# A change to a kernel

A Trainium2 kernel in raw Bass. Each change is traced through the code before it is run; then its result is given, and at the end why.

## The inputs

From the reference program:

~~~python
D_MODEL = 1024
BATCH = 1
SEQ = 512
DEPTH = 1
HEAD_DIM = 64
FOX_HEADS = 8
SB_HEADS = 4
POOL_GROUPS = 4
POOL_WINDOWS = (2, 4, 8, 16)
POOL_GROUP_DIM = 64
FOX_W = FOX_HEADS * HEAD_DIM
SB_W = SB_HEADS * HEAD_DIM
POOL_W = POOL_GROUPS * POOL_GROUP_DIM
D_MIX = FOX_W + POOL_W + SB_W
Q_BLOCK = 128
EPS = 1e-6
NEG = -1e30
IN_SPLITS = (
    FOX_W, FOX_W, FOX_W, FOX_W,
    FOX_HEADS,
    POOL_W, POOL_W,
    SB_W, SB_W, SB_W, SB_W,
)
D_IN = sum(IN_SPLITS)
PLE_DIM = 256
MIX_WIDTH = D_MODEL
ATTN_WIDTH = MIX_WIDTH // 2
CONV_WIDTH = MIX_WIDTH - ATTN_WIDTH
V_DIM = 64
NOPE_DIM = 64
ROPE_DIM = 32
N_ATTN_HEADS = ATTN_WIDTH // V_DIM
Q_RANK = D_MODEL // 4
KV_RANK = D_MODEL // 4
N_CONV_GROUPS = 8
CONV_K = 3
IN_COLS = Q_RANK + KV_RANK + ROPE_DIM + 3 * CONV_WIDTH
D_FF = ((8 * D_MODEL // 3 + 255) // 256) * 256
ROPE_THETA = 10000.0
_drawn_inputs = setup_inputs
def setup_inputs(seed=0):
    out = dict(first_inputs(seed))
    for name, value in second_inputs(seed + 1).items():
        if name != "x":
            out[name + "_2"] = value
    return out
def setup_inputs(seed=0):
    import zlib
    import numpy as np
    out = dict(_drawn_inputs(seed))
    spreads = {}
    factors = {'norm_g': 3.305,
     'q_norm_g': 31.107,
     'k_norm_g': 28.742,
     'pool_scale': 21.964,
     'ple_norm_2': 121.162,
     'mix_pre_norm_2': 8.0,
     'q_norm_2': 8.0,
     'kv_norm_2': 8.0,
     'attn_group_norm_2': 64.0,
     'conv_group_norm_2': 64.0,
     'mix_post_norm_2': 61.913,
     'ffn_pre_norm_2': 45.378,
     'ffn_post_norm_2': 63.124}
    for name, (base, spread) in spreads.items():
        noise = np.random.default_rng([zlib.crc32(name.encode()), seed]).standard_normal(out[name].shape)
        drawn = base * np.exp(spread * noise) if base else spread * noise
        out[name] = __import__('jax').numpy.asarray(drawn.astype(out[name].dtype))
    for name, factor in factors.items():
        out[name] = (out[name] * factor).astype(out[name].dtype)
    return out
~~~

## The kernel

This version passes the check below. Parts that the changes do not touch are left out, as marked.

~~~python
from contextlib import ExitStack
import numpy as np
import concourse.bass as bass
from concourse import mybir
P = 128
F32 = mybir.dt.float32
F32R = mybir.dt.float32r
BF16 = mybir.dt.bfloat16
I32 = mybir.dt.int32
ALU = mybir.AluOpType
ACT = mybir.ActivationFunctionType
AX_X = mybir.AxisListType.X
LOG_EXP = "natural_log_exp_and_others"
S, D = 512, 1024
T = S // P
KD = D // P
HD = 64
FOX_H, SB_H, MLA_H = 8, 4, 8
ROPE, HALF = 32, 16
QK2 = HD + ROPE
# ... lines 21 to 29 left out
Q_RING = 4
WINDOWS = (2, 4, 8, 16)
KERNEL = 3
# ... lines 33 to 35 left out
CW = 1024
# ... lines 37 to 45 left out
CH, NCH = {}, 0
for _name, _n in CHUNKS:
    CH[_name] = NCH
    NCH += _n
SHARED = CH["ple"]
# ... lines 51 to 60 left out
def psum_tiles():
    tiles = {}
# ... lines 63 to 103 left out
    for j in range(4):
        for i, name in enumerate(("c", "xv", "b")):
            tiles[name, j] = (n % 8, "dve", CH["conv"] + 3 * j + i)
            n += 1
        for i in range(4 if j == 1 else 0):
# ... lines 109 to 125 stand in the diff
    for t, g in OUT2_ORDER:
        tiles["out2a", t, g] = (((5, 7), (0, 1), (2, 3), (4, 6))[t][g], "dve",
                                CH["out2a"] + 2 * g + 1 if t == T - 1 else None)
        if (t, g) == (0, 1):
# ... lines 130 to 155 left out
def tile_counts(tiles):
    full, drained, before, out = 0, {"act": 0, "dve": 0, "dve_last": 0}, {}, {}
    for key, (bank, drainer, chunk) in tiles.items():
        if chunk is None:
            full += 1
        drained[drainer] += 1
        own = (drainer, drained[drainer])
        out[key] = (bank, ("tile", full) if chunk is None else ("chunk", chunk + 1), before.get(bank), own)
        before[bank] = own
    return out
def hybrid_kernel(nc, x_d, w_d, cols_d, pos_d, wpool_d, pt_d, gains_d, out_d):
    tiles = tile_counts(psum_tiles())
    with ExitStack() as ctx:
        def sb(name, shape, dt=F32):
            return ctx.enter_context(nc.sbuf_tensor(name, shape, dt))
        def sem(name):
            return ctx.enter_context(nc.semaphore(name))
        x_at = (nc.sbuf_base + 31) // 32 * 32
        x = sb("x", [P, T, D])
        h = sb("h", [P, 2, D])
        aT_hi = sb("aT_hi", [P, KD, S], F32R)
        aT_lo = sb("aT_lo", [P, KD, S], F32R)
# ... lines 178 to 184 stand in the diff
        g_col3 = sb("g_col3", [P, KD])
        R = sb("R", [P, S])
        PT = sb("PT", [P, 2, T, S])
        sp_sum = sb("sp_sum", [P, 2, 3, P])
        neg_tri_r = sb("neg_tri_r", [P, P], F32R)
        neg_one_r = sb("neg_one_r", [P, P], F32R)
        arena_at = nc.sbuf_base
        arena = sb("arena", [P, 19488])
        sp_parts = nc.alloc_sbuf_tensor_at("sp_parts", [P, 2, SP_SUMS + 3 * P], F32R, offset=arena_at)
        q_parts = nc.alloc_sbuf_tensor_at("q_parts", [P, FOX_H, S], F32R, offset=arena_at + 4 * 11296)
# ... lines 195 to 200 stand in the diff
        ident_b = sb("ident_b", [P, P], BF16)
        mask_le = sb("mask_le", [P, P], BF16)
        mask_lt = sb("mask_lt", [P, P], BF16)
        neg_tri = sb("neg_tri", [P, P])
# ... lines 205 to 210 left out
        cs = sb("cs", [P, 2, T, HALF])
# ... lines 212 to 217 left out
        PTf = PT[:, :, :, :].rearrange("p a b c -> p (a b c)")
        def view(base, at, *shape):
            v = base[:, at:at + int(np.prod(shape))]
            if len(shape) == 2:
                v = v.rearrange("p (a b) -> p a b", b=shape[1])
            elif len(shape) == 3:
                v = v.rearrange("p (a b c) -> p a b c", b=shape[1], c=shape[2])
            return v
        def ar(at, *shape):
            return view(arena, at, *shape)
# ... lines 228 to 235 left out
        sq_tmp = view(PTf, 0, 2, S)
        xp = view(PTf, 1024, 3, S + PAD)
        pooled = view(PTf, 2608, 2, S)
        lf = view(PTf, 3632, 3, T * FOX_H)
        cum = ar(0, S)[0:FOX_H]
        pt_of = [PT[:, 0, :, :], PT[:, 1, :, :]]
        sp = [PT[:, 0, :, :], ar(11296, T, S)]
        az = [PT[:, 1, :, :], ar(13344, T, S)]
        ea = [ar(15392, T, S), ar(17440, T, S)]
        y = ar(0, 4, S)
        u = ar(2048, 2, S + KERNEL - 1)
# ... lines 247 to 254 stand in the diff
        rope_t = view(PTf, 0, 4, MLA_H * HALF)
        y2 = [ar(5124 + t * D, D) for t in range(T - 1)] + [ar(18440, D)]
        act = ar(0, NF, S)
        sg_t = ar(11264, 2, S)
        emb = ar(12288, T, D)
        pe_raw = ar(2048, 2, S)
        post_t = view(PTf, 1024, 2, D)
        gate_t = view(PTf, 3072, 2, S)
# ... lines 263 to 268 left out
        g_col3_in, g_post_in = sem("g_col3_in"), sem("g_post_in")
        pt_in = sem("pt_in")
# ... lines 271 to 282 left out
        drained = {"act": sem("drained_act"), "dve": sem("drained_dve"), "dve_last": sem("drained_dve_last")}
# ... lines 284 to 291 left out
        sines = sem("sines")
# ... lines 293 to 299 left out
        mix_hi, mix_lo = sem("mix_hi"), sem("mix_lo")
        x_new = sem("x_new")
        lat_scaled, roped, conv_c, conv_y, sq_y = (sem("lat_scaled"), sem("roped"), sem("conv_c"), sem("conv_y"),
                                                   sem("sq_y"))
        sqs_made = sem("sqs_made")
        group_rsqrt, y2_made = sem("group_rsqrt"), sem("y2_made")
        ffn_scaled, ffn_gate, ffn_act = sem("ffn_scaled"), sem("ffn_gate"), sem("ffn_act")
# ... lines 307 to 312 stand in the diff
        def tbank(key):
            return bank[tiles[key][0]]
        out_tiles = [(g, t, slice(0, S), ("pgate", g, t)) for g in range(2) for t in range(T)][:-1]
# ... lines 316 to 347 left out
        def _(pool):
# ... lines 349 to 379 left out
            def split(c, s, shared, first=False, skipped=0, own=0, parts=2):
                r = s % RAW
                if not shared:
# ... lines 383 to 385 left out
                    pool.sem_inc(slot_free, 1)
# ... lines 387 to 389 left out
                else:
                    pool.wait_ge(hi_shared, c + (1 - SHARED - own))
                width = CW // parts
# ... lines 393 to 397 left out
            def splits(a, b, shared, skipped=0, own=0, parts=2):
                while (a % SLOTS or a < SLOTS) and a < b:
                    if a < RAW:
                        split_halves(a, a)
                    else:
                        split(a, a % SLOTS, shared, first=(a < SLOTS), skipped=skipped, own=own, parts=parts)
                    a += 1
                    if a == SLOTS:
                        masks()
                if b - a >= SLOTS:
                    with pool.Fori(a // SLOTS, b // SLOTS) as i:
                        for s in range(SLOTS):
                            split(i * SLOTS + s, s, shared, skipped=skipped, own=own, parts=parts)
# ... lines 411 to 417 stand in the diff
            splits(GATE_HI[0], GATE_HI[1], True, own=GATE_HI[0] - CH["pgate"])
            splits(GATE_HI[1], NCH, False, skipped=CH["pgate"] - SHARED + GATE_HI[1] - GATE_HI[0])
        @block.tensor
        def _(pe):
            mm = nc.tensor.matmul
            def bank_free(key):
                before = tiles[key][2]
                if before is not None:
                    pe.wait_ge(drained[before[0]], before[1])
# ... lines 427 to 435 left out
            def weights_moving(keys, chunks, width, k0=0, rows=0, ready=None, late=None, before_last=None):
# ... lines 437 to 455 left out
                for n in range(whole):
                    parts = chunk(chunks[n][0])
# ... lines 458 to 488 left out
            def left_row():
                base = split_tiles[0]
                split_tiles[0] += 2 * T
                return lambda t: pe.wait_ge(mix_lo, base + 2 * (t + 1))
            def left_ready(n=2 * T):
                split_tiles[0] += n
                pe.wait_ge(mix_lo, split_tiles[0])
# ... lines 496 to 599 left out
            for i in range(2):
                pe.wait_ge(pooled_made, i + 1)
                bank_free(("y", i))
                mm(tbank(("y", i))[:, :], wpool[:, i, :], pooled[:, i, :], start=True, stop=True).then_inc(tile_full, 1)
# ... lines 604 to 606 left out
            def softmax_attention(base, heads, score_, v_, beside, first=None, tail=None, tail_first=False):
                steps = heads * T
                def scores(m):
                    i, qb = m // T, m % T
# ... lines 611 to 616 left out
                    kw = (qb + 1) * P
                    score_(out[:, 0:kw], i, qb, kw)
                    mm(out[:, qb * P:kw], ident_b[:, :], mask_le[:, :], start=False, stop=True).then_inc(scored, 1)
                def turn_probs(m):
                    qb = m % T
# ... lines 622 to 628 left out
                def values(i0):
# ... lines 630 to 633 left out
                    for kb in range(T):
                        for i in (i0, i0 + 1):
                            r0 = (i % 2) * HD
                            last = mm(bank[6][r0:r0 + HD, kb * P:S], v_[:, kb, i * HD:(i + 1) * HD],
                                      pt_of[i % 2][:, kb, kb * P:S], start=(kb == 0), stop=(kb == T - 1),
                                      skip_group_check=True)
                    last.then_inc(pv_done, 2)
                for m in range(steps + LAG + 1):
# ... lines 642 to 655 stand in the diff
                key = (("sq", 0), ("sq", 1), ("sk", 0), ("sk", 1))[m // KD]
                n = m % KD
                k = SK_LAST[n] if key == ("sk", 1) else n
                hi, lo = chunk(CH["sq"] + m // KD)
                if n == 0:
                    bank_free(key)
                last = three(tbank(key)[:, :], hi[:, k * P:(k + 1) * P], lo[:, k * P:(k + 1) * P], aT_hi[:, k, :],
                             aT_lo[:, k, :], start=(n == 0), stop=(n == KD - 1))
# ... lines 664 to 684 left out
            pe.wait_ge(drained["dve"], tiles["y", 1][3][1])
# ... lines 686 to 701 left out
            pe.wait_ge(drained["dve"], tiles["sk", 1][3][1])
# ... lines 703 to 715 left out
            def rest(i):
                def add(kb, c0, weights, at, width, stop=False):
# ... lines 718 to 728 left out
                add(0, 2 * P, neg_one_r, SP_SUMS + P, 2 * P, True).then_inc(rest_full, 1)
                add(1, P, neg_tri_r, SP_AT[1], 3 * P)
                add(1, 2 * P, neg_one_r, SP_AT[2], P)
                add(1, 3 * P, neg_one_r, SP_SUMS, P, True).then_inc(rest_full, 1)
                add(3, 3 * P, neg_tri_r, SP_AT[3], P, True).then_inc(rest_full, 1)
                add(2, 2 * P, neg_tri_r, SP_AT[2], 2 * P)
                add(2, 3 * P, neg_one_r, SP_AT[3], P, True).then_inc(rest_full, 1)
            def sb_values(pair):
                heads = (2 * pair, 2 * pair + 1)
                pe.wait_ge(a_made, (heads[1] + 1) * T)
                if pair == 0:
                    pe.wait_ge(drained["dve"], tiles["out1a", 2][3][1])
# ... lines 741 to 892 left out
            for t in range(T):
                bank_free(("uv", t))
                at = slice(t * P, (t + 1) * P)
                for k in range(2):
# ... lines 897 to 902 stand in the diff
                g, t, kk = m // 16, m // 4 % 4, m % 4
                key = ("out2c", g, t)
                hi, lo = chunk(CH["out2c"] + 2 * g + kk // 2)
# ... lines 906 to 926 left out
            def out2a_tail(j):
                if j == 0:
                    left_ready(3)
# ... lines 930 to 938 stand in the diff
            for k in range(3):
                out2a_block(1, 0, k)
            out2a_block(0, 1, 2)
            left_ready(1)
            pe.wait_ge(pv_drained, (FOX_H + MLA_H) // 2)
# ... lines 944 to 983 left out
            def ffn_first():
                for b in range(3):
                    pe.wait_ge(drained["act"], tiles["ple", b % 2, 2 + b // 2][3][1])
# ... lines 987 to 998 left out
                pe.wait_ge(drained["act"], tiles["ple", 1, 3][3][1])
# ... lines 1000 to 1131 left out
        def _(act_):
            A = nc.scalar.activation
            steps, rsq, order, sq = [0], [0], [0], [0]
            junk = PTf[:, 3072:4096]
            def own(ins):
                steps[0] += 1
                ins.then_inc(act_step, 1)
                act_.wait_ge(act_step, steps[0])
            def drain(key, ins):
                order[0] += 1
                assert tiles[key][3] == ("act", order[0]), key
                ins.then_inc(drained["act"], 1)
            def copy(out, in_, scale=1.0):
                return A(out, in_, ACT.Copy, scale=scale)
            def rsqrt(at):
                rsq[0] += 1
                act_.wait_ge(ms_made, rsq[0])
                own(A(stat[:, 2, at], stat[:, 1, at], ACT.Ln))
                A(stat[:, 2, at], stat[:, 2, at], ACT.Exp, scale=-0.5).then_inc(rs_made, 1)
# ... lines 1151 to 1156 left out
            def split_hi(out, in_, scale=1.0):
                copy(out, in_, scale).then_inc(mix_hi, 1)
# ... lines 1159 to 1164 left out
            act_.dma_start(g_row[:, :], gains_d[0, 0, :].rearrange("(k p) -> k p", p=P)).then_inc(g_col_in, 16)
# ... lines 1166 to 1188 left out
            def qk_rows(name, base):
                for t in range(T):
                    if base and t == 0:
                        act_.wait_ge(tile_full, tiles["qT", FOX_H // 2 - 1][1][1])
                    full(act_, (name, t))
                    copy(qk_raw[:, t, :], tbank((name, t))[:, :], stat[:, 3, t:t + 1]).then_inc(act_step, 1)
                    steps[0] += 1
                    n = base + t
                    if n >= 2:
                        act_.wait_ge(qk_reduced, n - 1)
                    A(sq_tmp[:, n % 2, :], tbank((name, t))[:, :], ACT.Square, scale=stat[:, 3, t:t + 1])\
                        .then_inc(qk_squared, 1)
# ... lines 1201 to 1211 stand in the diff
                    for n, r in enumerate((slice(0, HD), slice(HD, P))):
                        copy(dst[r, 2 * i + n, :], tbank((name, i))[r, :], scale[r]).then_inc(made, 1)
# ... lines 1214 to 1220 stand in the diff
            for t in range(T):
                full(act_, ("fv", t))
                drain(("fv", t), copy(fv[:, t, :], tbank(("fv", t))[:, :], stat[:, 3, t:t + 1]))
            heads_hi("qT", q_parts, col("gq"), q_hi)
            qk_rows("fk", T)
            rsqrt(slice(16, 48))
            for t in range(T):
                full(act_, ("sf", t))
                drain(("sf", t), copy(sf[:, t, :], tbank(("sf", t))[:, 0:SF_W], stat[:, 3, t:t + 1]))
            act_.wait_ge(lf_abs, 1)
            own(A(lf[:, 1, :], lf[:, 1, :], ACT.Exp, scale=-1.0))
            A(lf[:, 1, :], lf[:, 1, :], ACT.Ln, bias=1.0).then_inc(lf_exp, 1)
            act_.wait_ge(angles, 1)
            A(cs[:, 0, :, :], cs[:, 0, :, :], ACT.Sin).then_inc(sines, 1)
            A(cs[:, 1, :, :], cs[:, 1, :, :], ACT.Sin).then_inc(sines, 1)
# ... lines 1236 to 1250 left out
            for n in range(2):
# ... lines 1252 to 1254 left out
                first = slice(n, Q_RING, 2)
# ... lines 1256 to 1265 left out
            def softmax_attention(base, heads, pair_out, beside, behind=None):
                steps_ = heads * T
                for m in range(steps_ + 3):
                    if beside is not None:
                        beside(m)
                    if m < steps_:
                        n = base + m
                        kw = (m % T + 1) * P
                        act_.wait_ge(maxed, n + 1)
                        if m >= 4:
                            act_.wait_ge(turned, n - 3)
                        A(P_buf[:, n % 4, 0:kw], bank[n % 3][:, 0:kw], ACT.Exp, bias=negmax[:, n % 8:n % 8 + 1],
                          accum_out=esum[:, n % 8:n % 8 + 1]).then_inc(exped, 1)
                    if m >= 3:
                        n, i, qb = base + m - 3, (m - 3) // T, (m - 3) % T
                        act_.wait_ge(turned, n + 1)
                        if qb == 0 and i >= 2:
                            act_.wait_ge(pv_done, base // T + i // 2 * 2)
                        copy(pt_of[i % 2][:, 0:qb + 1, qb * P:(qb + 1) * P],
                             bank[3 + n % 2][:, 0:(qb + 1) * P].rearrange("p (a b) -> p a b", b=P))\
                            .then_inc(pt_made, 1)
                        if pair_out is not None and qb == 1 and i >= 2 and i % 2 == 0:
                            pair_out(i // 2 - 1)
                    if behind is not None:
                        behind(m)
                if pair_out is not None:
                    pair_out(heads // 2 - 1)
# ... lines 1293 to 1329 left out
            def sp_high(i):
# ... lines 1331 to 1337 left out
                copy(sp_parts[:, 0, SP_SUMS:], sp_sum[:, i % 2, :, :].rearrange("p a b -> p (a b)")).then_inc(sp_hi, 1)
# ... lines 1339 to 1391 left out
            for name, dst, w, at0 in (("lq", lat_q, LQ_W, 48), ("lkv", lat_kv, RANK, 52)):
                for t in range(T):
                    full(act_, (name, t))
                    own(copy(dst[:, t, :], tbank((name, t))[:, 0:w], stat[:, 3, 4 + t:5 + t]))
                    drain((name, t), A(PTf[:, 3072:3072 + RANK], tbank((name, t))[:, 0:RANK], ACT.Square,
                                       scale=stat[:, 3, 4 + t:5 + t], accum_out=stat[:, 0, at0 + t:at0 + t + 1]))
            rsqrt(slice(48, 56))
            for j in range(4):
                if j == 3:
                    act_.wait_ge(w_used, CH["conv"] + 12)
                    for i in range(3):
                        split_hi(aT_hi[:, 4 + i, :], y[:, i, :], col("gc", i))
                act_.wait_ge(conv_y, j + 1)
                A(sqs[:, 1, :] if j == 0 else sq2[:, j % 2, :], y[:, j, :], ACT.Square).then_inc(sq_y, 1)
                if j == 1:
                    for i in range(4):
                        full(act_, ("latT", i))
# ... lines 1409 to 1440 stand in the diff
                        act_.wait_ge(group_rsqrt, 1)
                    full(act_, ("out2c", g, t))
                    drain(("out2c", g, t), copy(y2[t][:, g * 512:(g + 1) * 512], tbank(("out2c", g, t))[:, :],
                                                stat[:, 3, 60 + t:61 + t]))
            act_.wait_ge(mix_lo, 6 * T + KD + 9)
            act_.dma_start(pe_raw, pt_d).then_inc(pt_in, 16)
            softmax_attention(FOX_H * T, MLA_H, pair_out, out2c_out)
            act_.dma_start(g_col3[:, :], gains_d[2, 0, :].rearrange("(k p) -> p k", p=P),
                            allow_slow_non_contiguous=True).then_inc(g_col3_in, 16)
            rsqrt(slice(56, 60))
            act_.wait_ge(pt_in, 16)
            act_.wait_ge(w_used, CH["out2c"] + 4)
            for k in range(2):
                copy(aT_hi[:, 4 + k, :], pe_raw[:, k, :]).then_inc(p_hi, 1)
            def weights_hi(c, s, used=None):
                act_.wait_ge(raw_in[s % RAW], (c - s % RAW) * (16 // RAW) + 16)
                if used is not None:
                    act_.wait_ge(w_used, used)
                copy(w_hi[:, s, :], raw[:, s % RAW, :]).then_inc(hi_shared, 1)
            def next_hi(c):
                weights_hi(c, c % SLOTS, used=c - 3)
            def ple_out(t):
                for g in range(2):
                    full(act_, ("ple", g, t))
                    drain(("ple", g, t), copy(emb[:, t, g * 512:(g + 1) * 512], tbank(("ple", g, t))[:, :]))
# ... lines 1466 to 1506 left out
            act_.dma_start(g_post[:, :], gains_d[5, :, :]).then_inc(g_post_in, 16)
# ... lines 1508 to 1510 left out
            def stage(k, slot, used=None):
# ... lines 1512 to 1515 left out
                copy(aT_hi[:, slot, :].unsqueeze(1), act[:, bass.ds(k, 1), :]).then_inc(stage_hi, 1)
# ... lines 1517 to 1531 left out
            act_.dma_start(g_post[:, :], gains_d[4, :, :]).then_inc(g_post_in, 16)
# ... lines 1533 to 1571 left out
        def _(dve):
            V = nc.vector
            steps, rsq, order, lows, sqn, hn, xn = [0], [0], [0], [0], [0], [0], [0]
            def own(ins):
                steps[0] += 1
                ins.then_inc(dve_step, 1)
                dve.wait_ge(dve_step, steps[0])
            def drain(key, ins):
                order[0] += 1
                assert tiles[key][3] == ("dve", order[0]), (key, order[0])
                ins.then_inc(drained["dve"], 1)
            def stt(out, in0, scalar, in1, op0, op1):
                return V.scalar_tensor_tensor(out=out, in0=in0, scalar=scalar, in1=in1, op0=op0, op1=op1)
            def mean_square(at, width, ss=None):
                rsq[0] += 1
                V.tensor_scalar(stat[:, 1, at], stat[:, 0, at] if ss is None else ss, 1.0 / width, EPS, ALU.mult,
                                ALU.add).then_inc(ms_made, 1)
            def newton(c, times=None):
# ... lines 1590 to 1592 left out
                own(V.tensor_scalar(r, r, -0.5, 1.5, ALU.mult, ALU.add))
                if times is None:
                    own(V.tensor_scalar(r, r, y0, None, ALU.mult))
                else:
# ... lines 1597 to 1602 stand in the diff
                own(stt(stat[:, 3, at], stat[:, 3, at], 1.5, stat[:, 2, at], ALU.add, ALU.mult))
            def split_lo(key, out, in_, hi, scale=None):
                lows[0] += 1
                dve.wait_ge(mix_hi, lows[0])
                if scale is None:
                    ins = V.tensor_tensor(out, in_, hi, ALU.subtract)
                else:
                    ins = stt(out, in_, scale, hi, ALU.mult, ALU.subtract)
                ins.then_inc(mix_lo, 1)
                if key is not None:
                    order[0] += 1
                    assert tiles[key][3] == ("dve", order[0]), key
                    dve.wait_ge(mix_lo, lows[0])
                    V.sem_inc(drained["dve"], 1)
# ... lines 1617 to 1634 left out
            V.sem_inc(r_made, 1)
            dve.wait_ge(const_in, 48)
            own(V.tensor_scalar(col("gq"), col("gq"), HD ** -0.5, None, ALU.mult))
            def scaled(key, out):
                full(dve, key)
                drain(key, V.tensor_tensor(out, tbank(key)[:, :], R[:, :], ALU.mult))
                dve.wait_ge(drained["dve"], order[0])
            def gate_rows(name, n, b0):
                for i in range(n):
                    scaled((name, i), gate[:, b0 + i, :])
                    V.sem_inc(gate_scaled, 1)
# ... lines 1646 to 1669 left out
            V.tensor_scalar(trn, trn, -1.0, float(np.pi / 2), ALU.mult, ALU.add).then_inc(angles, 1)
            for n, rows in enumerate((slice(HD, P), slice(0, HD))):
                own(V.memset(k_low[rows, n:FOX_H:2, :].bitcast(F32), 0.0))
            def heads_lo(name, dst, lows_of, scale, hi, made):
                for i in range(FOX_H // 2):
                    dve.wait_ge(hi, 2 * i + 2)
                    for n, (r, other) in enumerate(((slice(0, HD), slice(HD, P)), (slice(HD, P), slice(0, HD)))):
                        ins = stt(lows_of[r if lows_of is k_low else other, 2 * i + n, :], tbank((name, i))[r, :], scale[r],
                                  dst[r, 2 * i + n, :].bitcast(F32), ALU.mult, ALU.subtract)
                        ins.then_inc(made, 1)
# ... lines 1680 to 1682 left out
                    V.sem_inc(drained["dve"], 1)
            heads_lo("qT", q_parts, q_parts, col("gq"), q_hi, q_lo)
            full(dve, ("R1", 0))
            drain(("R1", 0), V.tensor_copy(R[:, :], tbank(("R1", 0))[:, :]))
            dve.wait_ge(drained["dve"], order[0])
            qk_norm(T)
            dve.wait_ge(drained["act"], tiles["sf", T - 1][3][1])
# ... lines 1690 to 1694 left out
            stt(lf[:, 2, :], lf[:, 0, :], 0.0, lf[:, 1, :], ALU.min, ALU.subtract).then_inc(lf_made, 1)
# ... lines 1696 to 1700 left out
            ins = V.tensor_tensor_scan(cum, one_row, tbank(("lfT", 0))[0:FOX_H, :], 0.0, ALU.mult, ALU.add)
            drain(("lfT", 0), ins)
            dve.wait_ge(drained["dve"], order[0])
            for n, (at, width) in enumerate(((0, S // 2), (S // 2, S))):
# ... lines 1705 to 1707 left out
                stt(lo, cum[:, 0:width], middle, hi.bitcast(F32), ALU.subtract, ALU.subtract).then_inc(c_split, 1)
            for i in range(2):
# ... lines 1710 to 1715 left out
                src, dst, reach = a, b, 0
                w = 1
                halves = (WINDOWS[2 * i], WINDOWS[2 * i + 1])
                while w < halves[1]:
# ... lines 1720 to 1726 left out
                    src, dst = dst, (c if dst is b else b)
# ... lines 1728 to 1744 left out
            def softmax_attention(base, heads, pair_out, beside=None, ahead_of_last=None):
                steps_ = heads * T
                for m in range(steps_ + 1):
                    if m < steps_:
                        n = base + m
                        kw = (m % T + 1) * P
                        dve.wait_ge(scored, n + 1)
                        V.tensor_reduce(negmax[:, n % 8:n % 8 + 1], bank[n % 3][:, 0:kw], AX_X, ALU.max, negate=True)\
                            .then_inc(maxed, 1)
                    if m > 0:
                        n = base + m - 1
                        kw = ((m - 1) % T + 1) * P
                        dve.wait_ge(exped, n + 1)
                        own(V.reciprocal(erec[:, n % 8:n % 8 + 1], esum[:, n % 8:n % 8 + 1]))
                        V.tensor_scalar(P_buf[:, n % 4, 0:kw], P_buf[:, n % 4, 0:kw], erec[:, n % 8:n % 8 + 1],
                                        None, ALU.mult).then_inc(normed, 1)
                    if m % (2 * T) == T + 1 and m > 2 * T:
                        pair_out(m // (2 * T) - 1)
                    if beside is not None:
                        beside(m)
                if ahead_of_last is not None:
                    ahead_of_last()
                pair_out(heads // 2 - 1)
# ... lines 1768 to 1790 left out
            def sb_softplus(i, at=None, between=None):
                for n, kb in enumerate(SB_ORDER, i * T):
# ... lines 1793 to 1798 left out
                    else:
                        stt(r, z_tile(i, kb), 0.0, log, ALU.max, ALU.add).then_inc(sp_made, 1)
# ... lines 1801 to 1805 left out
                V.tensor_tensor(sums[:, 2, :], own_sp[:, 1, 3 * P:S], sums[:, 0, :], ALU.add).then_inc(sp_summed, 1)
            def sp_low(i):
                for n, kb in enumerate(SB_ORDER, 5 * i):
                    dve.wait_ge(sp_hi, n + 1)
                    at = slice(SP_AT[kb], SP_AT[kb] + S - kb * P)
                    V.tensor_tensor(sp_parts[:, 1, at], sp[i % 2][:, kb, kb * P:S], sp_parts[:, 0, at].bitcast(F32),
                                    ALU.subtract).then_inc(sp_parted, 1)
                dve.wait_ge(sp_hi, 5 * i + 5)
                V.tensor_tensor(sp_parts[:, 1, SP_SUMS:], sp_sum[:, i % 2, :, :].rearrange("p a b -> p (a b)"),
                                sp_parts[:, 0, SP_SUMS:].bitcast(F32), ALU.subtract).then_inc(sp_parted, 1)
# ... lines 1816 to 1819 left out
            def add_out1(key, half, t):
# ... lines 1821 to 1824 left out
                V.tensor_tensor(at, at, tbank((key, t))[:, :], ALU.add).then_inc(x_new, 1)
# ... lines 1826 to 1828 left out
                V.sem_inc(drained["dve"], 1)
            dve.wait_ge(drained["dve"], order[0])
# ... lines 1831 to 1874 left out
            dve.wait_ge(drained["act"], tiles["lkv", T - 1][3][1])
# ... lines 1876 to 1880 left out
            V.sem_inc(lat_scaled, 1)
# ... lines 1882 to 1888 left out
            dve.wait_ge(sines, 2)
            w = [rope_t[:, j, 0:T * HALF].rearrange("p (a b) -> p a b", b=HALF) for j in range(4)]
            rotate(lat_q[:, :, RANK:RANK + HALF], lat_q[:, :, RANK + HALF:LQ_W], cs[:, 0, :, :], cs[:, 1, :, :], w)
            V.sem_inc(roped, 1)
            full(dve, ("R2", 0))
            drain(("R2", 0), V.tensor_copy(R[:, :], tbank(("R2", 0))[:, :]))
            dve.wait_ge(drained["dve"], order[0])
            own(V.memset(u[:, :, 0:KERNEL - 1], 0.0))
            def conv_lo(j):
                split_lo(None, aT_lo[:, 4 + j, :], y[:, j, :], aT_hi[:, 4 + j, :].bitcast(F32), col("gc", j))
            for j in range(4):
                uj = u[:, j % 2, :]
                full(dve, ("c", j))
                drain(("c", j), V.tensor_tensor(uj[:, KERNEL - 1:], tbank(("c", j))[:, :], R[:, :], ALU.mult))
                dve.wait_ge(drained["dve"], order[0])
                full(dve, ("xv", j))
                ins = V.tensor_tensor(uj[:, KERNEL - 1:], uj[:, KERNEL - 1:], tbank(("xv", j))[:, :], ALU.mult)
                drain(("xv", j), ins)
                dve.wait_ge(drained["dve"], order[0])
# ... lines 1908 to 1912 left out
                ins = V.tensor_tensor(y[:, j, :], y[:, j, :], tbank(("b", j))[:, :], ALU.mult)
                drain(("b", j), ins)
                dve.wait_ge(drained["dve"], order[0])
                V.sem_inc(conv_y, 1)
                if j == 3:
                    conv_lo(0)
                    conv_lo(1)
                dve.wait_ge(sq_y, j + 1)
                if j > 0:
                    own(V.tensor_tensor(sqs[:, 1, :], sqs[:, 1, :], sq2[:, j % 2, :], ALU.add))
                if j == 1:
# ... lines 1924 to 1931 stand in the diff
                sn, cn = (cs[:, j, t, :].unsqueeze(1).unsqueeze(1).broadcast_to([P, MLA_H, 2, HALF]) for j in (0, 1))
                by_cos, by_sin = (view(PTf, 2 * j * MLA_H * HALF, MLA_H, 2, HALF) for j in (0, 1))
                own(V.tensor_tensor(by_cos, qr, cn, ALU.mult))
                own(V.tensor_tensor(by_sin, qr, sn, ALU.mult))
# ... lines 1936 to 1950 stand in the diff
                split_lo(None, aT_lo[:, pair, :], out, aT_hi[:, pair, :].bitcast(F32), col("ga", pair))
                if pair > 0:
# ... lines 1953 to 1959 stand in the diff
                    w = post_t[:, t % 2, lo_c:hi_c]
                    own(stt(w, value, stat[:, 3, at:at + 1], g_post[:, lo_c:hi_c], ALU.mult, ALU.mult))
                if between:
                    between()
                xn[0] += 1
                V.tensor_tensor(x[:, t, :], x[:, t, :], post_t[:, t % 2, :], ALU.add).then_inc(x_new, 1)
            def out2_half(n):
                t, g = OUT2_ORDER[n]
                key = ("out2a", t, g)
                full(dve, key)
                at = y2[t][:, g * 512:(g + 1) * 512]
                stt(at, tbank(key)[:, :], stat[:, 3, 56 + t:57 + t], at, ALU.mult, ALU.add).then_inc(y2_made, 1)
# ... lines 1972 to 1974 left out
                V.sem_inc(drained["dve"], 1)
# ... lines 1976 to 1986 left out
            dve.wait_ge(g_post_in, 16)
# ... lines 1988 to 1996 left out
            V.sem_inc(drained["dve"], 1)
            for k in range(2):
                dve.wait_ge(p_hi, k + 1)
                V.tensor_tensor(aT_lo[:, 4 + k, :], pe_raw[:, k, :], aT_hi[:, 4 + k, :].bitcast(F32),
                                ALU.subtract).then_inc(p_split, 1)
# ... lines 2002 to 2027 left out
            V.sem_inc(r_made, 1)
            dve.wait_ge(g_post_in, 32)
# ... lines 2030 to 2033 left out
            drain(("R3", 0), V.tensor_copy(R[:, :], tbank(("R3", 0))[:, :]))
            dve.wait_ge(drained["dve"], order[0])
            def emb_row(t):
                own(stt(emb[:, t, :], emb[:, t, :], stat[:, 3, 40 + t:41 + t], g_post[:, :], ALU.mult, ALU.mult))
            def ffn_rows(f, slot, c, first=False):
# ... lines 2039 to 2044 left out
                V.tensor_tensor(act[:, bass.ds(f, 1), :], sg_t[:, slot, :].unsqueeze(1),
                                bank[2 * slot + 1][:, :].unsqueeze(1), ALU.mult).then_inc(ffn_act, 1)
# ... lines 2047 to 2050 left out
            V.sem_inc(emb_made, 1)
            def stage(k, slot):
                dve.wait_ge(stage_hi, k + 1)
                V.tensor_tensor(aT_lo[:, slot, :].unsqueeze(1), act[:, bass.ds(k, 1), :],
                                aT_hi[:, slot, :].bitcast(F32).unsqueeze(1), ALU.subtract).then_inc(staged, 1)
# ... lines 2056 to 2068 left out
            dve.wait_ge(g_post_in, 48)
            def down_read(t):
                for g in range(2):
                    V.sem_inc(drained["dve_last"], 1)
# ... lines 2073 to 2090 left out
def cut_moving(w, ks, at=slice(None)):
# ... lines 2092 to 2102 left out
        c.extend(cut_moving(w, ks, at) for ks in groups)
    def still(w, at, n):
        c.extend(cut_still(w, slice(at + i * P, at + (i + 1) * P)) for i in range(n))
    for at in (fq, fv, fk):
        moving(w_in, slice(at, at + S), pairs)
    moving(np.concatenate([w_in[:, sv:sv + SB_H * HD], w_in[:, ff:ff + FOX_H]], axis=1), slice(None), threes)
    for at, n in ((pg, 2), (px, 2), (fg, 4), (sg, 2), (sq, 2), (sk, 2)):
# ... lines 2110 to 2117 left out
        for at in (cc, cx, cb):
# ... lines 2119 to 2131 left out
    moving(w_down, slice(None), [(k,) for k in range(NF)])
# ... lines 2133 to 2173 left out
~~~

## The check

Each version is built for the chip and then run in the instruction-level simulator with its race detector on. The run must end, and the outputs must be finite and agree with the reference within bounds. A version can fail by a data race, a semaphore race, a deadlock, NaN or inf, wrong values, a read of memory that it has not written, or a refusal by the build. The simulator fills memory that was never written with NaN and refuses most reads of bytes that still belong to an earlier tile.

## Change 1, to the kernel above

~~~diff
--- before.py
+++ after.py
@@ -109,17 +109,17 @@
             tiles["latT", i] = (n % 8, "dve", None)
             n += 1
         if j == 1:
-            tiles["krT", 0] = (n % 8, "act", None)
+            tiles["krT", 0] = (n % 8, "dve", None)
             n += 1
     for t in range(T):
         for g in range(2):
             tiles["uq", t, g] = ((2 * t + g + 1) % 8, "act", CH["uq"] + 1 if (t, g) == (T - 1, 1) else None)
     for i in range(4):
-        tiles["uk", i] = (1 + i, "act", CH["uk"] if i == 3 else None)
+        tiles["uk", i] = (1 + i, "dve", CH["uk"] if i == 3 else None)
     tiles["ssc", 0] = (7, "dve", None)
     group("uv", (5, 6, 0, 3), "act", ("uv", 0))
     for i in range(MLA_H):
-        tiles["q2T", i] = ((2, 1, 0, 4, 5, 6, 3, 7)[i], "act", None)
+        tiles["q2T", i] = ((2, 1, 0, 5, 3, 4, 6, 7)[i], "dve", None)
     for g in range(2):
         for t in range(T):
             tiles["out2c", g, t] = (SIDE[t % 2], "act", CH["out2c"] + 2 * g + 1 if t == T - 1 else None)
@@ -178,7 +178,9 @@
         raw = sb("raw", [P, RAW, CW])
         w_hi = sb("w_hi", [P, SLOTS, CW], F32R)
         w_lo = sb("w_lo", [P, SLOTS, CW], F32R)
+        g_post_at = (nc.sbuf_base + 31) // 32 * 32
         g_post = sb("g_post", [P, D])
+        k2_low_last = nc.alloc_sbuf_tensor_at("k2_low_last", [P, 2, S], F32R, offset=g_post_at)
         g_row = sb("g_row", [KD, P])
         g_col = sb("g_col", [P, KD])
         g_col2 = sb("g_col2", [P, KD])
@@ -195,6 +197,9 @@
         k_low = nc.alloc_sbuf_tensor_at("k_low", [P, FOX_H, S], F32R, offset=arena_at + 4 * 15392)
         k_twice = nc.alloc_sbuf_tensor_at("k_twice", [P, FOX_H, S], F32R, offset=x_at)
         q_high = nc.alloc_sbuf_tensor_at("q_high", [P, Q_RING, S], F32R, offset=arena_at)
+        q2_high = nc.alloc_sbuf_tensor_at("q2_high", [P, MLA_H, S], F32R, offset=arena_at + 4 * 8200)
+        k2_high = nc.alloc_sbuf_tensor_at("k2_high", [P, MLA_H, S], F32R, offset=arena_at + 4 * 12296)
+        k2_low_first = nc.alloc_sbuf_tensor_at("k2_low_first", [P, MLA_H - 2, S], F32R, offset=arena_at)
         lat_parts = nc.alloc_sbuf_tensor_at("lat_parts", [P, 2, 4, S], F32R, offset=arena_at + 4 * 8200)
         c_parts = sb("c_parts", [P, 3 * S // 2], F32R)
         ident = sb("ident", [P, P])
@@ -247,8 +252,6 @@
         sqs = ar(3076, 2, S)
         sq2 = ar(4100, 2, S)
         q2 = ar(5124, T, UQ_W)
-        q2T = ar(8200, MLA_H, S)
-        k2T = ar(12296, MLA_H, S)
         v2 = ar(16392, T, S)
         lat_q = ar(16388, T, LQ_W)
         lat_kv = ar(5124, T, RANK)
@@ -307,6 +310,13 @@
         left_free, stage_hi, staged = sem("left_free"), sem("stage_hi"), sem("staged")
         p_hi, p_split, emb_made = sem("p_hi"), sem("p_split"), sem("emb_made")
         pgate_made, out_made = sem("pgate_made"), sem("out_made")
+        k2_rope_hi, k2_rope_lo, k2_rope_in = sem("k2_rope_hi"), sem("k2_rope_lo"), sem("k2_rope_in")
+        k2_hi, k2_lo, q2_hi, q2_lo = sem("k2_hi"), sem("k2_lo"), sem("q2_hi"), sem("q2_lo")
+        pool_step, pool_roped = sem("pool_step"), sem("pool_roped")
+        def q2_low(i):
+            return (aT_lo if i % 2 else aT_hi)[:, i // 2, :]
+        def k2_low(i):
+            return k2_low_first[:, i, :] if i < MLA_H - 2 else k2_low_last[:, i - MLA_H + 2, :]
         def full(eng, key):
             kind, n = tiles[key][1]
             eng.wait_ge(tile_full if kind == "tile" else w_used, n)
@@ -411,7 +421,28 @@
                     a = b // SLOTS * SLOTS
                 for c in range(a, b):
                     split(c, c % SLOTS, shared, skipped=skipped, own=own, parts=parts)
-            splits(0, SHARED, False, parts=4)
+            turns = [0]
+            def own(ins):
+                turns[0] += 1
+                ins.then_inc(pool_step, 1)
+                pool.wait_ge(pool_step, turns[0])
+            def rotate_q(t):
+                pool.wait_ge(drained["act"], tiles["uq", t, 1][3][1])
+                qr = q2[:, t, :].rearrange("p (h c) -> p h c", c=QK2)[:, :, HD:]\
+                    .rearrange("p h (a b) -> p h a b", b=HALF)
+                sn, cn = (cs[:, j, t, :].unsqueeze(1).unsqueeze(1).broadcast_to([P, MLA_H, 2, HALF]) for j in (0, 1))
+                by_cos, by_sin = (view(PTf, 512 + 2 * j * MLA_H * HALF, MLA_H, 2, HALF) for j in (0, 1))
+                own(nc.gpsimd.tensor_tensor(by_cos, qr, cn, ALU.mult))
+                own(nc.gpsimd.tensor_tensor(by_sin, qr, sn, ALU.mult))
+                own(nc.gpsimd.tensor_tensor(qr[:, :, 0, :], by_cos[:, :, 0, :], by_sin[:, :, 1, :], ALU.subtract))
+                nc.gpsimd.tensor_tensor(qr[:, :, 1, :], by_cos[:, :, 1, :], by_sin[:, :, 0, :], ALU.add)\
+                    .then_inc(pool_roped, 1)
+            splits(0, CH["out2c"], False, parts=4)
+            pool.wait_ge(sines, 2)
+            rotate_q(1)
+            pool.wait_ge(pool_roped, 1)
+            rotate_q(3)
+            splits(CH["out2c"], SHARED, False, parts=4)
             splits(SHARED, CH["ffn"] + SLOTS, True, parts=4)
             splits(CH["ffn"] + SLOTS, CH["pgate"], True)
             splits(CH["pgate"], GATE_HI[0], False, skipped=CH["pgate"] - SHARED)
@@ -642,14 +673,18 @@
                     if m < steps:
                         scores(m)
                     done = m - LAG - 1
-                    if done >= 0 and done % (2 * T) == 2 * T - 1:
+                    pair_done = done >= 0 and done % (2 * T) == 2 * T - 1
+                    if pair_done:
+                        if m < steps:
+                            beside(m)
                         values(done // T - 1)
                     if tail_first and m == steps:
                         tail(0)
                     if LAG <= m < steps + LAG:
                         turn_probs(m - LAG)
                     if m < steps:
-                        beside(m)
+                        if not pair_done:
+                            beside(m)
                     elif tail and m < steps + LAG and not (tail_first and m == steps):
                         tail(m - steps)
             def sqk_piece(m):
@@ -897,6 +932,7 @@
                     last = three(tbank(("uv", t))[:, :], lat_parts[:, 0, 2 + k, at], lat_parts[:, 1, 2 + k, at],
                                  hi[:, k * S:(k + 1) * S], lo[:, k * S:(k + 1) * S], start=(k == 0), stop=(k == 1))
                 last.then_inc(w_used if t == T - 1 else tile_full, 1)
+            pe.wait_ge(pool_roped, 2)
             turn_heads("q2T", MLA_H, QK2, lambda t, i: q2[:, t, i * QK2:(i + 1) * QK2], roped, 2)
             left_ready(4)
             def out2c_piece(m):
@@ -930,9 +966,19 @@
                 for g, k in (((0, 0), (0, 1)), ((0, 2),), ((1, 0), (1, 1)))[j]:
                     out2a_block(0, g, k)
             def mla_score(out, i, qb, kw):
-                mm(out, q2T[0:QK2, i, qb * P:(qb + 1) * P], k2T[0:QK2, i, 0:kw], start=True, stop=False)
+                at = slice(qb * P, (qb + 1) * P)
+                if qb == 0:
+                    pe.wait_ge(q2_hi, i + 1)
+                    pe.wait_ge(q2_lo, i + 1)
+                mm(out, q2_high[0:QK2, i, at], k2_high[0:QK2, i, 0:kw], start=True, stop=False)
+                mm(out, q2_low(i)[0:QK2, at], k2_high[0:QK2, i, 0:kw], start=False, stop=False)
+                mm(out, q2_high[0:QK2, i, at], k2_low(i)[0:QK2, 0:kw], start=False, stop=False)
+            pe.wait_ge(k2_rope_hi, 2)
+            pe.wait_ge(k2_rope_in, 32)
+            pe.wait_ge(k2_hi, MLA_H)
+            pe.wait_ge(k2_lo, MLA_H)
             softmax_attention(FOX_H * T, MLA_H, mla_score, v2, out2c_piece,
-                              first=lambda m: pe.wait_ge(drained["act"], tiles["q2T", 2][3][1]),
+                              first=lambda m: pe.wait_ge(drained["dve"], tiles["q2T", 2][3][1]),
                               tail=out2a_tail, tail_first=True)
             pe.wait_ge(exped, (FOX_H + MLA_H) * T)
             pe.wait_ge(pt_made, (FOX_H + MLA_H) * T)
@@ -1201,11 +1247,6 @@
                     act_.wait_ge(qk_squared, n + 1)
                     order[0] += 1
                     nc.scalar.sem_inc(drained["act"], 1)
-            def heads_out(name, n, width, dst, scale=None):
-                for i in range(n):
-                    full(act_, (name, i))
-                    drain((name, i), copy(dst[0:width, i, :], tbank((name, i))[0:width, :],
-                                          1.0 if scale is None else scale))
             def heads_hi(name, dst, scale, made):
                 for i in range(FOX_H // 2):
                     full(act_, (name, i))
@@ -1214,7 +1255,6 @@
             act_.wait_ge(const_in, 48)
             act_.wait_ge(r_made, 1)
             qk_rows("fq", 0)
-            act_.dma_start(g_post[:, :], gains_d[3, :, :]).then_inc(g_post_in, 16)
             act_.dma_start(g_col2[:, :], gains_d[1, 0, :].rearrange("(k p) -> p k", p=P),
                             allow_slow_non_contiguous=True).then_inc(g_col2_in, 16)
             rsqrt(slice(16, 48))
@@ -1409,32 +1449,41 @@
                         split_hi(lat_parts[:, 0, i, :], tbank(("latT", i))[:, :],
                                  col("gq2", i) if i < 2 else col("gkv2", i - 2))
                     full(act_, ("krT", 0))
-                    own(copy(k2T[HD:QK2, 0, :], tbank(("krT", 0))[0:ROPE, :]))
-                    order[0] += 1
-                    assert tiles["krT", 0][3] == ("act", order[0])
-                    nc.scalar.sem_inc(drained["act"], 1)
-                    own(copy(k2T[HD:QK2, 1:, :], k2T[HD:QK2, 0:1, :].broadcast_to([ROPE, MLA_H - 1, S])))
+                    copy(k2_high[HD:QK2, 0, :], tbank(("krT", 0))[0:ROPE, :]).then_inc(k2_rope_hi, 1)
+                    act_.wait_ge(k2_rope_hi, 1)
+                    copy(k2_high[HD:QK2, 1:, :], k2_high[HD:QK2, 0:1, :].bitcast(F32)
+                         .broadcast_to([ROPE, MLA_H - 1, S])).then_inc(k2_rope_hi, 1)
             split_hi(aT_hi[:, 7, :], y[:, 3, :], col("gc", 3))
             for t in range(T):
                 for g in range(2):
                     full(act_, ("uq", t, g))
                     drain(("uq", t, g), copy(q2[:, t, g * 384:(g + 1) * 384], tbank(("uq", t, g))[:, 0:384],
                                              QK2 ** -0.5))
+            act_.wait_ge(k2_rope_lo, 1)
+            act_.wait_ge(mix_lo, 6 * T + KD + 9)
+            rope_low = k2_low_last[HD:QK2, 0:1, :].bitcast(F32)
+            act_.dma_start(k2_low_first[HD:QK2, :, :].bitcast(F32), rope_low.broadcast_to([ROPE, MLA_H - 2, S]))\
+                .then_inc(k2_rope_in, 16)
+            act_.dma_start(k2_low_last[HD:QK2, 1:2, :].bitcast(F32), rope_low).then_inc(k2_rope_in, 16)
             for i in range(4):
                 full(act_, ("uk", i))
-                own(copy(k2T[0:HD, 2 * i, :], tbank(("uk", i))[0:HD, :]))
-                drain(("uk", i), copy(k2T[0:HD, 2 * i + 1, :], tbank(("uk", i))[HD:P, :]))
+                copy(k2_high[0:HD, 2 * i, :], tbank(("uk", i))[0:HD, :]).then_inc(k2_hi, 1)
+                copy(k2_high[0:HD, 2 * i + 1, :], tbank(("uk", i))[HD:P, :]).then_inc(k2_hi, 1)
             for t in range(T):
                 full(act_, ("uv", t))
                 drain(("uv", t), copy(v2[:, t, :], tbank(("uv", t))[:, :]))
-            heads_out("q2T", MLA_H, QK2, q2T)
             rsqrt(slice(60, 64))
+            for i in range(MLA_H):
+                full(act_, ("q2T", i))
+                copy(q2_high[0:QK2, i, :], tbank(("q2T", i))[0:QK2, :]).then_inc(q2_hi, 1)
             def pair_out(pair):
                 act_.wait_ge(pv_done, FOX_H + 2 * pair + 2)
                 out = bank[6][:, :]
                 split_hi(aT_hi[:, pair, :], out, col("ga", pair))
                 A(sqs[:, 0, :] if pair == 0 else sq2[:, pair % 2, :], out, ACT.Square).then_inc(sq_y, 1)
             def out2c_out(m):
+                if m == MLA_H * T:
+                    act_.dma_start(g_post[:, :], gains_d[3, :, :]).then_inc(g_post_in, 16)
                 if m % 4 == 0 and 0 < m <= 32:
                     g, t = (m // 4 - 1) // T, (m // 4 - 1) % T
                     if m == 4:
@@ -1597,6 +1646,8 @@
                     own(V.tensor_scalar(r, r, y0, times, ALU.mult, ALU.mult))
             def rsqrt(at, width, ss=None):
                 mean_square(at, width, ss)
+                roots(at)
+            def roots(at):
                 dve.wait_ge(rs_made, rsq[0])
                 own(V.tensor_tensor(stat[:, 3, at], stat[:, 2, at], stat[:, 2, at], ALU.mult))
                 own(stt(stat[:, 3, at], stat[:, 3, at], -0.5, stat[:, 1, at], ALU.mult, ALU.mult))
@@ -1924,8 +1975,17 @@
                     for i in range(4):
                         split_lo(("latT", i), lat_parts[:, 1, i, :], tbank(("latT", i))[:, :],
                                  lat_parts[:, 0, i, :].bitcast(F32), col("gq2", i) if i < 2 else col("gkv2", i - 2))
+                    dve.wait_ge(k2_rope_hi, 1)
+                    V.tensor_tensor(k2_low_last[HD:QK2, 0, :], tbank(("krT", 0))[0:ROPE, :],
+                                    k2_high[HD:QK2, 0, :].bitcast(F32), ALU.subtract).then_inc(k2_rope_lo, 1)
+                    dve.wait_ge(k2_rope_lo, 1)
+                    order[0] += 1
+                    assert tiles["krT", 0][3] == ("dve", order[0])
+                    V.sem_inc(drained["dve"], 1)
             V.sem_inc(sqs_made, 1)
-            for t in range(T):
+            conv_lo(2)
+            conv_lo(3)
+            for t in (0, 2):
                 dve.wait_ge(drained["act"], tiles["uq", t, 1][3][1])
                 qr = q2[:, t, :].rearrange("p (h c) -> p h c", c=QK2)[:, :, HD:]\
                     .rearrange("p h (a b) -> p h a b", b=HALF)
@@ -1936,15 +1996,38 @@
                 own(V.tensor_tensor(qr[:, :, 0, :], by_cos[:, :, 0, :], by_sin[:, :, 1, :], ALU.subtract))
                 own(V.tensor_tensor(qr[:, :, 1, :], by_cos[:, :, 1, :], by_sin[:, :, 0, :], ALU.add))
             V.sem_inc(roped, 1)
+            for i in range(4):
+                for n, r in enumerate((slice(0, HD), slice(HD, P))):
+                    dve.wait_ge(k2_hi, 2 * i + n + 1)
+                    V.tensor_tensor(k2_low(2 * i + n)[0:HD, :], tbank(("uk", i))[r, :],
+                                    k2_high[0:HD, 2 * i + n, :].bitcast(F32), ALU.subtract).then_inc(k2_lo, 1)
+                dve.wait_ge(k2_lo, 2 * i + 2)
+                order[0] += 1
+                assert tiles["uk", i][3] == ("dve", order[0])
+                V.sem_inc(drained["dve"], 1)
             full(dve, ("ssc", 0))
             drain(("ssc", 0), V.reduce_sum(stat[:, 0, 60:64], tbank(("ssc", 0))[:, :].rearrange("p (a b) -> p a b", b=P),
                                            axis=AX_X))
-            conv_lo(2)
-            conv_lo(3)
             dve.wait_ge(drained["dve"], order[0])
             own(V.tensor_tensor(stat[:, 0, 60:64], stat[:, 0, 60:64], stat[:, 2, 4:8], ALU.mult))
-            rsqrt(slice(60, 64), 512)
+            mean_square(slice(60, 64), 512)
+            def q2_low_part(i):
+                dve.wait_ge(q2_hi, i + 1)
+                V.tensor_tensor(q2_low(i)[0:QK2, :], tbank(("q2T", i))[0:QK2, :],
+                                q2_high[0:QK2, i, :].bitcast(F32), ALU.subtract).then_inc(q2_lo, 1)
+                dve.wait_ge(q2_lo, i + 1)
+                order[0] += 1
+                assert tiles["q2T", i][3] == ("dve", order[0])
+                V.sem_inc(drained["dve"], 1)
+            def q2_late(m):
+                if m < 3:
+                    q2_low_part(5 + m)
+            for i in range(3):
+                q2_low_part(i)
+            roots(slice(60, 64))
             V.tensor_tensor(stat[:, 3, 60:64], stat[:, 3, 60:64], stat[:, 3, 4:8], ALU.mult).then_inc(group_rsqrt, 1)
+            for i in range(3, 5):
+                q2_low_part(i)
             def mla_pair(pair):
                 out = bank[6][:, :]
                 dve.wait_ge(sq_y, 4 + pair + 1)
@@ -1953,7 +2036,7 @@
                     own(V.tensor_tensor(sqs[:, 0, :], sqs[:, 0, :], sq2[:, pair % 2, :], ALU.add))
                 dve.wait_ge(mix_lo, lows[0])
                 V.sem_inc(pv_drained, 1)
-            softmax_attention(FOX_H * T, MLA_H, mla_pair)
+            softmax_attention(FOX_H * T, MLA_H, mla_pair, q2_late)
             V.sem_inc(sqs_made, 1)
             def add_post(t, halves, at, between=None):
                 for n, (lo_c, hi_c, value) in enumerate(halves):
~~~

### Trace

**Step 1. Hunks in order.**
- `psum_tiles`: `krT`, `uk` and `q2T` change drainer from "act" to "dve". The `q2T` banks become (2,1,0,5,3,4,6,7).
- `k2_low_last` [P,2,S] is aliased onto `g_post`.
- `q2_high` goes at arena word 8200, `k2_high` at 12296, and `k2_low_first` [P,6,S] at word 0. `q2T` and `k2T` are removed.
- New semaphores: `k2_rope_*`, `k2_hi/lo`, `q2_hi/lo`, `pool_step`, `pool_roped`. `q2_low(i)` uses aT_hi/aT_lo slots 0 to 3.
- Pool: `rotate_q(1)` and `rotate_q(3)` go between two `splits` calls, with scratch in PTf 512..1023.
- PE: `beside` runs before `values` when a pair is done, `pool_roped` is waited on before `q2T`, and `mla_score` has three matmuls.
- ACT: `heads_out` is gone, the g_post load moves to `m == 32`, two rope DMAs are added, and the high parts are made.
- DVE: low parts of krT, uk and q2T are made, `conv_lo(2)` and `conv_lo(3)` come earlier, t is 0 and 2 only, `rsqrt` is split into `mean_square` and `roots`, and `q2_late` is added.

**Step 2. Drain order.**
Do the asserts hold? For "dve", the tiles dict gives latT 0..3, krT, the j=2 and j=3 conv tiles, uk 0..3, ssc, then q2T 0..7. DVE runs latT, krT, conv j=2 and 3, uk, ssc, then q2T 0..2, 3..4 and 5..7 (in `q2_late`). For "act" it is uq, uv, out2c, which is ACT's order. The counts agree.

**Step 3. Banks around the attention.**
Scores use banks 0 to 2, which were q2T 2, 1 and 0. PE waits for `tiles["q2T", 2][3][1]`, the third drain. Probability turns use banks 3 and 4. Bank 3 held head 4, drained before DVE enters the attention. Bank 4 held head 5, drained by `q2_late(0)`, and the turn of probability 1 needs `normed`, which DVE issues at m=2, after it. Heads 6 and 7 drain at m=1 and m=2, and bank 6 is used by `values` only after a full pair. ACT's read of each q2T bank is covered because DVE waits for `q2_hi` before it drains. No cycle appears, since ACT makes all eight high parts without waiting for `q2_lo`.

**Step 4. Pool.**
`rotate_q(1)` waits for the uq drain, and `CH["out2c"]` chunks come later than the uq chunks, so Pool has already split what uq needs. Scratch: by_cos is 512..767 and by_sin 768..1023, while DVE uses 0..511. Each operation whose result a later one in `rotate_q` reads passes through `own`, which the Trainium skill's GPSIMD reference requires where another core's bytes could be read. The operands are SBUF only, legal for GpSimd. PE waits for `pool_roped` at 2 and for `roped`.

**Step 5. q2_low in aT slots.**
`pair_out(0)` writes aT_hi slot 0, where q2_low(0) lives. It first waits for `pv_done` of heads 0 and 1, which follows their scores on PE. q2_low(1) in aT_lo slot 0 is overwritten by `split_lo` after `mix_hi`, also later. Pairs 1 to 3 repeat this.

**Step 6. g_post alias.**
k2_low_last is read for heads 6 and 7, up to score m=31. The g_post DMA is issued at ACT's m=32. ACT waited at m=31 for `maxed` of n+1 = 64, which follows `scored` 64. Every read has finished. The first `g_post_in` count is still 16, so `dve.wait_ge(g_post_in, 16)` gets its row.

**Step 7. k2_low_first against y and u.**
It covers words 0..3071: y is 0..2047 and u is 2048..3075. The rope DMA into partitions 64..95 follows `act_.wait_ge(mix_lo, 6 * T + KD + 9)`. conv_lo(3) is now before DVE's rotation and does not depend on that DMA, so the wait can be met. DVE's own writes to partitions 0..63 come after its conv_lo(3) and after ACT's `k2_hi`, behind ACT's last y read. This place is ordered.

**Step 8. Who else writes words 0..3071 while MLA runs?**
An unchanged line gives `pe_raw = ar(2048, 2, S)`, that is words 2048..3071 on all 128 partitions. k2_low_first head i lies at 512·i: head 4 at 2048..2559 and head 5 at 2560..3071. pe_raw is therefore exactly k2_low(4) and k2_low(5). Its load is also unchanged:
`act_.wait_ge(mix_lo, 6 * T + KD + 9)`
`act_.dma_start(pe_raw, pt_d).then_inc(pt_in, 16)`
`softmax_attention(FOX_H * T, MLA_H, pair_out, out2c_out)`
The load is issued before ACT's first MLA step. Before the change only u was there, already dead.

**Step 9. Does anything separate that load from the score reads?**
PE reads `k2_low(i)[0:QK2, 0:kw]` for i=4 at m=16..19 and for i=5 at m=20..23. PE's waits ahead include `k2_rope_hi` 2, `k2_rope_in` 32, `k2_hi` 8 and `k2_lo` 8, then `q2_hi` and `q2_lo` at each head start. None names `pt_in`. The printed wait on `pt_in` is on ACT, after its attention loop. ACT waits for `mix_lo` 41 before the load, and that value is reached by the conv low parts, not by any MLA score. So the DMA write and PE's reads are unordered in both directions.

**Step 10. Could the load at least be harmless?**
DVE's writes of k2_low(4) and k2_low(5) precede it: ACT's `rsqrt(slice(60, 64))` waits for `ms_made`, which DVE sends after its `k2_lo` waits. The load therefore lands on finished low parts, and DVE does not write them again. On the usual timing PE would read PLE input as the low part of k for heads 4 and 5, which is also wrong numerically. The rope DMA into the same words (partitions 64..95) has no ACT completion wait before the pe_raw load, so those two DMA writes are also unordered. The skill's DMA page says two DMAs through one engine are not ordered without a completion semaphore.

**Step 11. Remaining places.**
krT's high copy precedes DVE's subtraction by `k2_rope_hi`, and the copy to the other heads waits for the first. The rope DMA source, k2_low_last slot 0 rows 64..95, is complete by `k2_rope_lo`. The operands of the new matmuls are F32R with matching partitions 0..95. Moving `beside` ahead of `values` changes only PE order within one step.

**Step 12. Weighing.**
Slots, drains and aliases hold except for the load of `pe_raw`. Two unordered overlaps are expected there: first the rope DMA and the pe_raw DMA, then the pe_raw DMA and PE's reads for heads 4 and 5. They exist on every schedule, and the race detector should report them before the output comparison sees the bad values. The forecast is a data race.

Verdict before the run: it fails with a data race (chance of passing: 5 in 100).

### Result

The version failed with a data race.

~~~text
RaceCondition: Single-core race (core 0)
WRITE(arena) without proper synchronization with prior op WRITE(k2_low_first_57) that updates k2_rope_in to 16, but this WRITE only waited on k2_rope_in >= 0. Both are SDMA packets (numbered per (queue, engine) ring, over the whole run, in the order their producers registered them): prior is packets on HWDGE queue of Activation (qActDynamicHW) engines 0,1,2,3,4,5,6,7,8,9,10,11,12,13,14,15 (#25 on engine 0); current is packets on HWDGE queue of Activation (qActDynamicHW) engines 0,1,2,3,4,5,6,7,8,9,10,11,12,13,14,15 (#27 on engine 0): the two DMAs spray these bytes over their engines differentl [cut]
Prior Instruction I-5432 : ACT DMACopy wait:S[mix_lo]>=41 out=[dt.float32@k2_low_first_57_set+196608:[[3072, 32], [512, 6], [1, 512]]] in=[dt.float32@k2_low_last_49_set+65536:[[1024, 32], [0, 6], [1, 512]]] queue=qActDynamicHW mode=Copy oob_is_err=True cce_op=AluOpType.bypass single_packet=False ant_dge_precooked=False  update:S[k2_rope_in]+=16
Current Instruction I-5475 : ACT DMACopy wait:S[mix_lo]>=41 out=[dt.float32@arena_set+2048:[[19488, 128], [1, 1024]]] in=[dt.float32@in_pt_set:[[1024, 128], [1, 1024]]] queue=qActDynamicHW mode=Copy oob_is_err=True cce_op=AluOpType.bypass single_packet=False ant_dge_precooked=True  update:S[pt_in]+=16
~~~

## Trying a fix

Step 10 found this fault: `k2_rope_in` reaches 16 with the rope DMA, I-5432, while I-5475, the `pe_raw` load, waited on it only for 0. Step 9's overlap shares the cause. The load needs a place after all score reads; ACT's step `m == MLA_H * T` supplies one.

~~~diff
--- before.py
+++ after.py
@@ -1485,4 +1485,5 @@
                 if m == MLA_H * T:
                     act_.dma_start(g_post[:, :], gains_d[3, :, :]).then_inc(g_post_in, 16)
+                    act_.dma_start(pe_raw, pt_d).then_inc(pt_in, 16)
                 if m % 4 == 0 and 0 < m <= 32:
                     g, t = (m // 4 - 1) // T, (m // 4 - 1) % T
@@ -1493,5 +1494,4 @@
                                                 stat[:, 3, 60 + t:61 + t]))
             act_.wait_ge(mix_lo, 6 * T + KD + 9)
-            act_.dma_start(pe_raw, pt_d).then_inc(pt_in, 16)
             softmax_attention(FOX_H * T, MLA_H, pair_out, out2c_out)
             act_.dma_start(g_col3[:, :], gains_d[2, 0, :].rearrange("(k p) -> p k", p=P),
~~~

At step 32 ACT has waited for `maxed` 64, which follows `scored` 64 and, before that, PE's waits for `k2_rope_in` 32 and `k2_lo` 8. Both overlaps should close. `pt_in` still rises once, before its only printed wait. The words stay free of printed writers until then. The remaining risk is a second fault that the early stop hid, in left-out lines or in the Pool rotation; it is moderate beside a repair that looks firm. Chance of passing: 77 in 100.

The patched version passed the check.

The run confirms that the load at `m == MLA_H * T` closes the reported pair in the simulator; no chip ran the patched version. It cures the fault and keeps the whole change; only the load moves, behind the last score. "after all score reads" is too strong: heads 4 and 5 end at m=23, so `m == (MLA_H - 2) * T` in `out2c_out` would do. No run tested the unreported overlap with PE's reads alone.

## Why change 1 failed

The deciding rule is on the Trainium skill's DMA page: one queue does not order two DMAs; the completion semaphore does. Before the change the heads' keys were in `k2T` at word 12296, and only dead `u` lay under `pe_raw`. A chip would be harmed too: either write may land last, and an early load puts PLE input in place of low key parts (not run).

The trace in hindsight. The forecast was right. Step 8 found the shared words and step 10 the pair in the message, which step 12 ranked first. One phrase fails: step 10's "lands on finished low parts" holds only for DVE's partitions 0 to 63, since partitions 64 to 95 await the rope DMA, as the end of that step itself says. The overlap of step 9 is not in the message; the patched version lacks it, because `maxed` 64 precedes the load. Step 4 assumed that the uq chunks precede `CH["out2c"]`, whose table is left out; the pass supports that order in the simulator. The pass also found no fault with the drains, the `g_post` alias and `q2_low`.

To carry over. When a change places a new buffer over arena words, list every unchanged view of those words with its engine accesses and DMAs. For each write through such a view, check that it is ordered after the completion of every earlier write and read of the new buffer, or that it and the reads of its data are complete before the new buffer's first write.
